# A change to a kernel

A Trainium2 kernel in Tile. Each change is traced through the code before it is run; then its result is given, and at the end why.

## The inputs

From the reference program:

~~~python
D_MODEL = 1024
BATCH = 1
SEQ = 1024
DEPTH = 2
GRID_W = 64
CTX_LEN = 256
N_MIXERS = 2
EXPAND = 2
D_INNER = EXPAND * D_MODEL
HG_HEAD_DIM = 128
HG_HEADS = D_INNER // HG_HEAD_DIM
HG_CHUNK = 32
N_HG_LAYERS = (DEPTH + 1) // 2
MLA_NOPE_DIM = 128
MLA_ROPE_DIM = 64
MLA_V_DIM = 128
MLA_HEADS = D_INNER // MLA_V_DIM
MLA_Q_RANK = D_MODEL // 4
MLA_KV_RANK = D_MODEL // 8
MLA_SCALE = (MLA_NOPE_DIM + MLA_ROPE_DIM) ** -0.5
N_MLA_LAYERS = DEPTH // 2
ROPE_THETA = 10000.0
ROPE_AXIS_DIM = MLA_ROPE_DIM // 2
Q_BLOCK = 128
NORM_EPS = 1e-6
kernel_name = "hybrid_hgrn2_mla_dit_trunk"
_drawn_inputs = setup_inputs
def setup_inputs(seed: int = 0) -> dict:
    key = jax.random.key(seed)
    ks = jax.random.split(key, 20)
    f32 = jnp.float32
    def w(k, shape, fan_in):
        return jax.random.normal(k, shape, f32) * fan_in ** -0.5
    def gain(k, shape):
        return 1.0 + 0.1 * jax.random.normal(k, shape, f32)
    mla_in = MLA_Q_RANK + MLA_KV_RANK + MLA_ROPE_DIM + D_INNER
    return {
        "x": jax.random.normal(ks[0], (BATCH, SEQ, D_MODEL), f32),
        "c": jax.random.normal(ks[1], (BATCH, D_MODEL), f32),
        "ctx": jax.random.normal(ks[2], (BATCH, CTX_LEN, D_MODEL), f32),
        "c_ctx": jax.random.normal(ks[3], (D_MODEL,), f32),
        "ada_w": w(ks[4], (DEPTH, D_MODEL, 3 * D_MODEL), D_MODEL),
        "ada_b": 0.02 * jax.random.normal(ks[5], (DEPTH, 3 * D_MODEL), f32),
        "norm_pre": gain(ks[6], (DEPTH, D_MODEL)),
        "norm_post": gain(ks[7], (DEPTH, D_MODEL)),
        "hg_w_in": w(ks[8], (N_HG_LAYERS, D_MODEL, 5 * D_INNER), D_MODEL),
        "hg_lb_logits": jax.random.normal(ks[9], (N_HG_LAYERS, 2, D_INNER), f32),
        "hg_o_norm": gain(ks[10], (N_HG_LAYERS, HG_HEAD_DIM)),
        "hg_w_out": w(ks[11], (N_HG_LAYERS, D_INNER, D_MODEL), D_INNER),
        "mla_w_in": w(ks[12], (N_MLA_LAYERS, D_MODEL, mla_in), D_MODEL),
        "mla_qa_norm": gain(ks[13], (N_MLA_LAYERS, MLA_Q_RANK)),
        "mla_w_qb": w(ks[14], (N_MLA_LAYERS, MLA_Q_RANK, MLA_HEADS * (MLA_NOPE_DIM + MLA_ROPE_DIM)), MLA_Q_RANK),
        "mla_kva_norm": gain(ks[15], (N_MLA_LAYERS, MLA_KV_RANK)),
        "mla_w_kvb": w(ks[16], (N_MLA_LAYERS, MLA_KV_RANK, MLA_HEADS * (MLA_NOPE_DIM + MLA_V_DIM)), MLA_KV_RANK),
        "mla_w_out": w(ks[17], (N_MLA_LAYERS, D_INNER, D_MODEL), D_INNER),
    }
def setup_inputs(seed=0):
    import zlib
    import numpy as np
    out = dict(_drawn_inputs(seed))
    spreads = {}
    factors = {'mla_qa_norm': 4.019}
    for name, (base, spread) in spreads.items():
        noise = np.random.default_rng([zlib.crc32(name.encode()), seed]).standard_normal(out[name].shape)
        drawn = base * np.exp(spread * noise) if base else spread * noise
        out[name] = __import__('jax').numpy.asarray(drawn.astype(out[name].dtype))
    for name, factor in factors.items():
        out[name] = (out[name] * factor).astype(out[name].dtype)
    return out
~~~

## The kernel

This version passes the check below. Parts that the changes do not touch are left out, as marked.

~~~python
from contextlib import ExitStack
from itertools import chain
import numpy as np
import concourse.bass as bass
import concourse.tile as tile
from concourse import mybir
F32 = mybir.dt.float32
F32R = mybir.dt.float32r
U8 = mybir.dt.uint8
AF = mybir.ActivationFunctionType
ALU = mybir.AluOpType
AX = mybir.AxisListType
PSUM = bass.MemoryType.PSUM
DRAM = bass.MemoryType.DRAM
P = 128
EPS = 1e-6
ROPE = 64
KVR = 128
QR = 256
def v32(ap):
    return ap.bitcast(F32)
def sub(base, off, dims):
    return bass.AP(
        tensor=base.tensor,
        offset=base.offset + off,
        ap=[list(base.ap[0])] + [list(d) for d in dims],
    )
class Net:
    def __init__(self, ctx, tc, a, dims):
        self.ctx, self.tc, self.nc, self.a = ctx, tc, tc.nc, a
        self.D, self.NH, self.NC, self.NL = dims
        self.KT = self.D // P
        self.NT = self.NC + self.NL
        self.DI = self.NH * P
        self.groups = [
            (g, min(4, self.NT - g)) for g in range(0, self.NT, 4)
        ]
        self.uid = 0
        self.qgs = [(b, min(4, self.NL - b)) for b in range(0, self.NL, 4)]
    def t(self, pool, shape, dt, tag, **kw):
        self.uid += 1
        return pool.tile(shape, dt, tag=tag, name=f"{tag}_{self.uid}", **kw)
# ... lines 43 to 58 left out
    def col(self, name):
        off, shape = VEC[name]
        n = int(np.prod(shape))
        v = self.vec[:, off : off + n]
        return v
    def rsq(self, pool, ss, n, width):
        nc = self.nc
        m = self.t(pool, [P, width], F32, "rsq_m")
        nc.gpsimd.tensor_scalar(m, ss, 1.0 / n, EPS, ALU.mult, ALU.add)
        nc.gpsimd.tensor_tensor(m, m, self.nhalf[:, :width], ALU.pow)
        return m
# ... lines 70 to 85 left out
    def silu_rows(self, pool, pp):
        nc, t, D, KT = self.nc, self.t, self.D, self.KT
        rows = []
        for s in range(2):
            r = t(pool, [P, D], F32, f"silu{s}")
            for h in range(0, KT, 4):
                n = min(4, KT - h)
                ps = t(pp, [P, 512], F32, "go"[s])
                nc.scalar.copy(r[:, h * P : (h + n) * P], self.spread(ps, self.csil[:, h : h + n, s]))
            rows.append(r)
        return rows
    def load_mask(self):
        nc = self.nc
        raw = self.t(self.wpool, [P, 5, P], F32, "raw")
        nc.sync.dma_start(raw, self.a["mask"])
        nc.vector.tensor_copy(self.mask, raw)
    def ada_tile(self, pool, wtag, rows, layer, n, streams):
        nc, t = self.nc, self.t
        w = t(pool, [P, self.D], F32, wtag)
        nc.sync.dma_start(w, self.a["ada_wT"][layer, n * P : (n + 1) * P, :])
        for i, s in enumerate(streams):
            dst = w if i == len(streams) - 1 else t(self.wpool, [P, self.D], F32, "raw")
            nc.vector.scalar_tensor_tensor(
                dst, w, 1.0, rows[s], ALU.mult, ALU.mult,
                accum_out=self.mod[:, layer, s, n : n + 1],
            )
    def ada_fix(self, layer, part, s):
        nc, KT = self.nc, self.KT
        v = lambda name: self.col(name).rearrange("p (l n) -> p l n", l=2)[:, layer]
        m = self.mod[:, layer, s, part * KT : (part + 1) * KT]
        nc.vector.tensor_add(m, m, v("ada_b")[:, part * KT : (part + 1) * KT])
        if part == 1:
            nc.vector.scalar_tensor_tensor(
                self.gain[:, layer, s], m, 1.0, v("norm_pre"), ALU.add, ALU.mult
            )
        if part == 2:
            nc.vector.tensor_mul(m, m, v("norm_post"))
    def ada_load(self, pool, k):
        for part in range(2):
            w = self.t(pool, [P, self.KT, P], F32, "adap" if (part, k) in ADA_PE else "ada")
            if (part, k) in ADA_PE:
                src = self.a["ada_nat"][part, k]
            else:
                n = part * self.KT + k
                src = self.a["ada_wT"][0, n * P : (n + 1) * P, :].rearrange("p (k c) -> p k c", c=P)
            self.nc.sync.dma_start(w, src)
            self.adas[part, k] = w
# ... lines 133 to 155 left out
    def silu_cols(self, pool):
        nc, t, KT = self.nc, self.t, self.KT
        cv = self.col("cvec").rearrange("p (s k) -> p k s", s=2)
        sg = t(pool, [P, KT, 2], F32, "csig")
        self.csil = t(pool, [P, KT, 2], F32, "csil")
        nc.scalar.activation(sg, cv, AF.Sigmoid)
        nc.vector.tensor_mul(self.csil, cv, sg)
        self.adas = {}
        self.bias1 = t(pool, [P, 2 * KT], F32, "bias1")
        nc.gpsimd.tensor_copy(self.bias1[:, :KT], self.col("ada_b")[:, :KT])
        nc.gpsimd.tensor_scalar(self.bias1[:, KT:], self.col("ada_b")[:, KT : 2 * KT], 1.0, None, ALU.add)
    def spread(self, ps, cols):
        n = cols.shape[1]
        for j in range(n):
            c = cols[:, j : j + 1].broadcast_to([P, P])
            self.nc.tensor.matmul(ps[:, j * P : (j + 1) * P], c, self.ident, start=True, stop=True)
        return ps[:, : n * P]
    def gate_row(self, pp, ptag, out, layer, s):
        KT = self.KT
        for h in range(0, KT, 4):
            n = min(4, KT - h)
            ps = self.t(pp, [P, 512], F32, ptag)
            row = self.spread(ps, self.mod[:, layer, s, 2 * KT + h : 2 * KT + h + n])
            self.nc.scalar.copy(out[:, h * P : (h + n) * P], row)
            yield
    def stream(self, tok):
        return 0 if tok < self.NC else 1
    def split(self, hi, lo, src, scale=None, eng=None):
        nc = self.nc
        if scale is not None:
            nc.scalar.activation(hi, src, AF.Copy, scale=scale)
            nc.vector.scalar_tensor_tensor(lo, src, scale, v32(hi), ALU.mult, ALU.subtract)
            return
        nc.scalar.copy(hi, src)
        (eng or nc.vector).tensor_tensor(lo, src, v32(hi), ALU.subtract)
# ... lines 191 to 227 left out
    def hidden(self, pool, pp, ptag, layer, g, xs, hh, hl, tag="h32", jtag="sqj", act=False, jpool=None):
        self.hidden_stats(pool, g, xs, jtag, act, jpool)
        for k in range(self.KT):
            self.hidden_k(pool, pp, ptag, layer, g, xs, hh, hl, k, tag, act)
    def mm3(self, ps, lh, ll, rh, rl, first, last):
        mm = self.nc.tensor.matmul
        mm(ps, lh, rh, start=first, stop=False)
        mm(ps, ll, rh, start=False, stop=False)
        mm(ps, lh, rl, start=False, stop=last)
    def pair(self, pool, shape, tag):
        lo = self.t(pool, shape, F32R, tag + "l")
        hi = self.t(pool, shape, F32R, tag + "h")
        return hi, lo
    def split_part(self, hi, lo, src, k):
        n = min(self.KT - k, max(1, self.KT // 2))
        sl = slice(k, k + n)
        raw = self.t(self.early, [P, n, P], F32, "wr")
        self.nc.sync.dma_start(raw, src[:, sl])
        self.split(hi[:, sl], lo[:, sl], raw)
    def load_split(self, pool, src, shape, tag, raws=None, eng=None):
        nc = self.nc
        hi, lo = self.pair(pool, shape, tag)
        step = max(1, 1024 // int(np.prod(shape[2:])))
        for k in range(0, shape[1], step):
            sl = slice(k, min(k + step, shape[1]))
            raw = self.t(raws or self.wpool, [P, sl.stop - k] + shape[2:], F32, "raw")
            nc.sync.dma_start(raw, src[:, sl])
            self.split(hi[:, sl], lo[:, sl], raw, eng=eng)
        return hi, lo
    def gates(self, h, m, ps, G, st, pool):
# ... lines 258 to 268 left out
        else:
            d = m - 1
            T, K = st["T"], st["K"]
# ... lines 272 to 294 left out
    def products(self, pp, st, G, lhs, rhs, lev):
# ... lines 296 to 301 left out
        A = st["A"]
# ... lines 303 to 305 left out
        elif lev >= 5:
            B = 1 << lev
# ... lines 308 to 312 left out
    def put(self, A, p3, lev):
        self.nc.vector.copy_predicated(A, self.mask[:, lev].unsqueeze(1).broadcast_to(list(A.shape)), p3)
# ... lines 315 to 330 left out
    def pair_products(self, pp, st, G, hi, lo):
        ps = self.t(pp, [P, 512], F32, "lv")
        parts = [(i, x) for i in range(2) for x in (hi, lo)]
        for n, (i, x) in enumerate(parts):
            self.nc.tensor.matmul(ps[:, :G], self.parity[:, i], x[:, i], start=n == 0, stop=n == 3)
        self.put(st["A"], ps[:, :G].rearrange("p (c t) -> p c t", t=P), 0)
    def levels(self, pool, pp, st, G):
# ... lines 338 to 340 left out
        XK, YK = st["K"][:, 0], st["K"][:, 1]
        XQ, YQ = st["QX"][:], st["QY"][:]
        T = st["T"]
        for lev in range(7):
            B = 1 << lev
            L = G // B
# ... lines 347 to 352 left out
            NK = t(pool, [P, G], F32, "KX") if lev < 6 else st["K"][:, 0]
            NQ = t(pool, [P, G], F32, f"QF{G}" if lev == 6 else "QX")
# ... lines 355 to 382 left out
            T = T2
            XK, XQ = NK[:] if lev < 6 else NK, NQ[:]
        st["KF"], st["KB"], st["QF"], st["QB"], st["T7"] = XK, YK, XQ, YQ, T
    def states(self, pool, pp, st, g, V, US):
        nc, t = self.nc, self.t
        c0, n = g
        NC, NT = self.NC, self.NT
# ... lines 390 to 414 left out
    def recur(self, sts, US):
        nc = self.nc
        NC, NT = self.NC, self.NT
# ... lines 418 to 432 left out
    def readout(self, h, pool, pp, st, g, V, Z, US, prev, yT):
# ... lines 434 to 446 left out
        for j in range(n):
            junk = t(pool, [P, P], mybir.dt.bfloat16, "ojunk")
            nc.scalar.activation(
                junk, o[:, j * P : (j + 1) * P], AF.Square, accum_out=ss[:, j : j + 1]
            )
        r = self.rsq(pool, ss[:, :n], P, n)
        on = t(pool, [P, 512], F32, "ev")
# ... lines 454 to 462 left out
    def load_qfb(self, wpool, h):
        return [
            self.load_split(wpool, self.a["w_qfbz"][h, :, m], [P, self.KT, P], "w")
            for m in range(3)
        ]
    def feed(self, pss, wq, g, hh, hl, k):
        sl = slice(g[0] * P, (g[0] + g[1]) * P)
        for ps, (wh, wl) in zip(pss, wq):
            self.mm3(ps, wh[:, k], wl[:, k], hh[:, k, sl], hl[:, k, sl], k == 0, k == self.KT - 1)
# ... lines 472 to 490 left out
    def hgrn(self, pool, wpool, pp, hh, hl, yT, wq0, ps0, side, late):
        nc, t, KT, a = self.nc, self.t, self.KT, self.a
        for h in range(self.NH):
            wq = wq0 if h == 0 else self.load_qfb(wpool, h)
            sts = []
            for c0, n in self.groups:
                G = n * P
# ... lines 498 to 515 left out
            V = V2[:, :, h % 2]
            wz = self.load_split(wpool, a["w_qfbz"][h, :, 3], [P, KT, P], "w")
            Z = t(pool, [P, self.NT * P], F32, "Z")
# ... lines 519 to 525 left out
            US = t(pool, [P, 2, self.NT, P], F32, "US")
# ... lines 527 to 532 left out
    def op_load(self, ypool, w, yT, k, tiles, keep=None, raws=None):
        nc, t, D = self.nc, self.t, self.D
        if keep is None:
            W = self.load_split(self.wpool, w[k], [P, 2, D // 2], "w", raws)
        elif k in keep:
            W = keep[k]
        else:
            own = len(keep) > W_BUFS["wl"]
            W = keep[k] = self.load_split(
# ... lines 542 to 550 left out
    def op_mm(self, acc, ld, j, k, first=None, last=None, only=(0, 1)):
        wh, wl, hi, lo = ld
        N = min(self.D, 512)
        first, last = k == 0 if first is None else first, k == self.NH - 1 if last is None else last
        sl = slice(j * P, (j + 1) * P)
        for b, ps in enumerate(acc):
            if b in only:
                bl = slice(b * N, (b + 1) * N)
                self.mm3(ps[:, :N], hi[:, sl], lo[:, sl], wh[:, bl], wl[:, bl], first, last)
    def op_run(self, groups, load, accs, done):
        NH = self.NH
        live = {}
# ... lines 563 to 580 left out
    def post_rms(self, pool, pss):
        nc, t = self.nc, self.t
        nb = len(pss)
        N = min(self.D, 512)
# ... lines 585 to 594 left out
    def post_out(self, pool, pss, x, gate, out):
        nc, t = self.nc, self.t
        N = min(self.D, 512)
        bls = [slice(b * N, (b + 1) * N) for b in range(len(pss))]
        r = self.post_rms(pool, pss)
        ys = []
        for ps, bl in zip(pss, bls):
            ys.append(t(pool, [P, 512], F32, "py"))
            nc.vector.tensor_tensor(ys[-1][:, :N], ps[:, :N], gate[:, bl], ALU.mult)
        for y, bl in zip(ys, bls):
            nc.vector.scalar_tensor_tensor(x[:, bl], y[:, :N], r[:, 0:1], x[:, bl], ALU.mult, ALU.add)
            nc.sync.dma_start(out[:, bl], x[:, bl])
    def post(self, pool, pss, x, gate, eng):
        nc, t = self.nc, self.t
        N = min(self.D, 512)
        r = self.post_rms(pool, pss)
        for b, ps in enumerate(pss):
            bl = slice(b * N, (b + 1) * N)
            y = t(pool, [P, 512], F32, "py")
            nc.vector.scalar_tensor_tensor(y[:, :N], ps[:, :N], r[:, 0:1], gate[:, bl], ALU.mult, ALU.mult)
            eng.tensor_tensor(x[:, bl], x[:, bl], y[:, :N], ALU.add)
# ... lines 616 to 676 left out
    def mla_rope(self, pool, zpool, pp, kp, a, st, qrD):
        nc, t, NL, NH = self.nc, self.t, self.NL, self.NH
        W = NH * ROPE
        N = min(512, W)
# ... lines 681 to 726 left out
    def attn_prep(self, pool, pp, a, st, qrD, zT, h, box):
        nc, t, NL = self.nc, self.t, self.NL
        LQ = NL * P
        wk = t(pool, [P, 4 * P], F32, "wk")
# ... lines 731 to 736 left out
        wv = t(pool, [P, P], F32, "wv32")
        wvh = t(pool, [P, P], F32R, "wvh")
        wvl = t(pool, [P, P], F32R, "wvl")
        nc.scalar.activation(wv, wk[:, 3 * P :], AF.Copy, scale=self.col("kva_norm"))
        self.split(wvh, wvl, wv)
        ps = t(pp, [P, 512], F32, G_TAG)
        for k in range(2):
# ... lines 744 to 773 left out
        for b, n in self.qgs:
# ... lines 775 to 779 left out
            yield
        box[h] = (qah, qal) + box["pair"][h % 2] + (wvh, wvl, z)
    def attn_scores(self, pool, pp, st, box, h, b, n, cell):
        nc, t, NT = self.nc, self.t, self.NT
        mm = nc.tensor.matmul
        N = n * P
# ... lines 786 to 789 left out
        sc = []
        m2 = t(pool, [P, 2, N], F32, "m2")
        for e in range(nb):
            m = min(2, NT - 2 * e)
# ... lines 794 to 799 left out
            sc.append((m, s))
            with self.tc.high_priority(offset=AT_PRIO):
                if e:
                    nc.vector.tensor_tensor(m2[:, :m], m2[:, :m], s[:, :m], ALU.max)
                else:
                    nc.vector.tensor_copy(m2[:, :m], s[:, :m])
            if e < nb - 1:
                yield
        mt = t(pp, [P, 2, 2 * P], F32, "mt")
        mf = m2[:, 0]
        with self.tc.high_priority(offset=AT_PRIO):
            if NT > 1:
                mf = t(pool, [P, N], F32, "mf")
                nc.vector.tensor_tensor(mf, m2[:, 0], m2[:, 1], ALU.max)
        yield
        for j in range(n):
            nc.tensor.transpose(mt[:, 0, j * P : (j + 1) * P], mf[:, j * P : (j + 1) * P], self.ident)
        mr = t(pool, [P, n], F32R, "mr")
        with self.tc.high_priority(offset=AT_PRIO):
            nc.vector.tensor_reduce(mr, mt[:, 0, :N].rearrange("p (j k) -> p j k", k=P), AX.X, ALU.max)
        yield
        for j in range(n):
            mm(
                mt[:, 1, j * P : (j + 1) * P], mr[:, j : j + 1].broadcast_to([P, P]), self.identr,
                start=True, stop=True,
            )
        with self.tc.high_priority(offset=AT_PRIO):
            nc.scalar.activation(rl[64:65, js], mt[64:65, 1, :N], AF.Copy, scale=-1.0)
        yield
        ps = []
        for e, (m, s) in enumerate(sc):
# ... lines 831 to 833 left out
            p = t(pool, [P, 2, N], F32, "p")
            with self.tc.high_priority(offset=EXP_PRIO):
                nc.scalar.activation(p[:, :m], s[:, :m], AF.Exp)
            ps.append((m, p))
# ... lines 838 to 841 left out
        if len(whole) > 1:
            l2 = t(pool, [P, 2, N], F32, "l2")
            add(l2, whole[0], whole[1], ALU.add)
            for p in whole[2:]:
                add(l2, l2, p, ALU.add)
        else:
            l2 = whole[0] if whole else None
        if l2 is not None:
            add(l, l2[:, 0], l2[:, 1], ALU.add)
        if ps[-1][0] == 1:
            last = ps[-1][1][:, 0]
            if l2 is None:
                nc.gpsimd.tensor_copy(l, last)
            else:
                add(l, l, last, ALU.add)
        cell["l"] = l
    def attn_split(self, pool, n, cell):
        if not cell or not cell["ps"]:
            return
        m, p = cell["ps"].pop(0)
        ph = self.t(pool, [P, 2, n * P], F32R, "ph")
        pl = self.t(pool, [P, 2, n * P], F32R, "pl")
        self.split(ph[:, :m], pl[:, :m], p[:, :m])
        cell["parts"].append((m, ph, pl))
    def attn_values(self, pool, pp, st, box, h, b, n, u, cell, yT):
        nc, t, NT = self.nc, self.t, self.NT
        N = n * P
        wvh, wvl, z = box[h][4:]
        acc = self.pv[:, u % 2]
        k = 0
        for m, ph, pl in cell["parts"]:
# ... lines 873 to 875 left out
            yield
        oh = t(pool, [P, N], F32R, "oh")
        ol = t(pool, [P, N], F32R, "ol")
        o32 = t(pool, [P, N], F32, "o32")
        nc.scalar.copy(o32, acc[:, :N])
        nc.scalar.copy(oh, o32)
        nc.gpsimd.tensor_tensor(ol, o32, v32(oh), ALU.subtract)
        yield
        ps = t(pp, [P, 512], F32, G_TAG)
        for j in range(n):
            nc.tensor.matmul(
                ps[:, 2 * P + j : 2 * P + j + 1], cell["l"][:, j * P : (j + 1) * P], self.ones, start=True, stop=True
            )
        self.mm3(ps[:, :N], wvh, wvl, oh, ol, True, True)
        rc = t(pool, [P, n], F32, "rc")
        nc.vector.reciprocal(rc, ps[:, 2 * P : 2 * P + n])
        row = self.lD[u : u + 1, :N]
        nc.sync.dma_start(row.rearrange("o (j p) -> p (o j)", p=P), rc)
        rb = t(pool, [P, N], F32, "rb")
        nc.sync.dma_start(rb, row.broadcast_to([P, N]))
        y = t(pool, [P, N], F32, "ya")
        nc.vector.tensor_tensor(y, ps[:, :N], z[:, b * P : b * P + N], ALU.mult)
        nc.gpsimd.tensor_tensor(y, y, rb, ALU.mult)
        nc.sync.dma_start(yT[h][:, b * P : b * P + N], y)
    def attend(self, pool, pp, a, st, qrD, zT, yT, box, tail):
        NL, NH = self.NL, self.NH
        self.pv = self.t(pp, [P, 2, 2 * P], F32, "pv")
        units = [(h, b, min(2, NL - b)) for h in range(NH) for b in range(0, NL, 2)]
        nb = -(-self.NT // 2)
        per = -(-NL // 2)
        prep = {}
        for h in range(1, NH):
            prep[h] = self.attn_prep(pool, pp, a, st, qrD, zT, h, box)
        low, old, was = None, None, None
        for u in range(len(units) + 1):
            cur, nxt, new, cell = None, None, None, None
            if u < len(units):
                h, b, n = units[u]
                cell = {}
                cur = self.attn_scores(pool, pp, st, box, h, b, n, cell)
                new = self.attn_values(pool, pp, st, box, h, b, n, u, cell, yT)
                nxt = prep.get(u // per + 1)
            for e in range(nb):
                if cur:
                    next(cur)
                elif e % 2 == 0:
                    next(tail, None)
                if was:
                    self.attn_split(pool, units[u - 1][2], was)
                if nxt and e in PREP_AT:
                    next(nxt, None)
            if nxt and u % per == per - 1:
                for _ in nxt:
                    pass
            for e in range(nb):
                if low:
                    next(low)
                if cur and e in MAX_AT:
                    next(cur)
            if low:
                next(low)
            if old:
                next(old, None)
            if cur:
                next(cur, None)
            old, low, was = low, new, cell
        next(tail, None)
        next(old, None)
        for _ in tail:
            pass
VEC = {}
def vec_layout(D, NH):
    KT = D // P
# ... lines 949 to 963 left out
def body(tc, a, out, dims):
    D, NH, NC, NL = dims
    NT = NC + NL
    with ExitStack() as ctx:
        net = Net(ctx, tc, a, dims)
        nc, t = net.nc, net.t
        cpool = ctx.enter_context(tc.tile_pool(name="cpool", bufs=1, reuse_waits="tile"))
        dpool = ctx.enter_context(tc.tile_pool(name="dpool", bufs=1, space=DRAM))
# ... lines 972 to 978 left out
        def load_x(x, tk):
            src = a["ctx"][tk * P : (tk + 1) * P] if tk < NC else a["x"][(tk - NC) * P : (tk - NC + 1) * P]
            nc.sync.dma_start(x, src)
        TP = lambda st_, name, bufs, **kw: st_.enter_context(
            tc.tile_pool(name=name, bufs=bufs, reuse_waits="tile", **kw)
        )
        wpool = Bufs(TP(ctx, "wpool", 1), W_BUFS)
        net.wpool = wpool
        hctx = ExitStack()
        hpool = TP(hctx, "hpool", 1)
        hshape = [P, net.KT, NT * P]
        hh, hl = t(hpool, hshape, F32R, "hh"), t(hpool, hshape, F32R, "hl")
        rctx = ExitStack()
        rpool = TP(rctx, "rpool", 1, side="right")
        gctx, p2 = ExitStack(), ExitStack()
        ga = TP(gctx, "hga", 2, space=PSUM)
        pp = Split(ga, {"g", "lv"}, TP(p2, "hgb", 2, space=PSUM))
        with ExitStack() as c1:
            pool = Bufs(TP(c1, "start", 1), START_BUFS)
            net.early = pool
            net.silu_cols(pool)
            g0, g1, rest = net.groups[0], net.groups[1:2], net.groups[2:]
            AH = min(5, net.KT)
            net.ada_load(pool, 0)
            rows = net.silu_rows(rpool, pp)
            xs = [t(pool, [P, D], F32, "x") for _ in range(g0[1])]
            for j, x in enumerate(xs):
                load_x(x, j)
            net.ada_load(pool, 1)
            net.bounds(pool)
            net.hidden_stats(pool, g0, xs)
            wq0 = [net.pair(wpool, [P, net.KT, P], "w") for m in range(3)]
            def part(i):
                for m, (hi, lo) in enumerate(wq0):
                    net.split_part(hi, lo, a["w_qfbz"][0, :, m], i)
            part(0)
            for k in range(2, AH):
                net.ada_load(pool, k)
            if net.KT > 1:
                part(net.KT // 2)
            ps0 = [[t(pp, [P, 512], F32, tag)[:, : g0[1] * P] for tag in ("g", "g", "o")]]
            xb = []
            for k in range(net.KT):
                if k + AH < net.KT:
                    net.ada_load(pool, k + AH)
                elif k + AH == net.KT:
                    for g in g1:
                        for j in range(g[1]):
                            xb.append(t(pool, [P, D], F32, ("ada", "adap")[j % 2]))
                            load_x(xb[-1], g[0] + j)
                for part in (1, 0):
                    net.ada_first(pool, pp, "lv", rows, part, k)
                net.hidden_k(pool, pp, "tp", 0, g0, xs, hh, hl, k, act=True)
                net.feed(ps0[0], wq0, g0, hh, hl, k)
                if k == max(0, net.KT - 3):
                    for g in g1:
                        net.hidden_stats(pool, g, xb)
            net.load_mask()
            for g in g1:
                ps0.append([t(pp, [P, 512], F32, tag)[:, : g[1] * P] for tag in B_TAGS])
                for k in range(net.KT):
                    net.hidden_k(pool, pp, "tp", 0, g, xb, hh, hl, k)
                    net.feed(ps0[1], wq0, g, hh, hl, k)
        todo = [(0, 2 * net.KT + k, (0, 1)) for k in range(net.KT)]
        todo += [(1, k, (0, 1)) for k in range(2 * net.KT)]
        todo += [(1, 2 * net.KT + k, (1,)) for k in range(net.KT)]
        yctx = ExitStack()
        with ExitStack() as c2:
            pool = Bufs(TP(c2, "hg", 1), HG_BUFS)
            share = -(-len(todo) // max(1, NH - 2))
            gates, rowgen = [], iter(())
            def side(h):
                nonlocal rowgen
                for layer, n, streams in todo[max(0, h - 1) * share : h * share]:
                    net.ada_tile(wpool, "raw", rows, layer, n, streams)
                if gates:
                    next(rowgen, None)
                elif h * share >= len(todo):
                    for layer, part, s in ((0, 2, 0), (0, 2, 1), (1, 0, 0), (1, 0, 1), (1, 1, 0), (1, 1, 1), (1, 2, 1)):
                        net.ada_fix(layer, part, s)
                    rctx.close()
                    gpool = TP(yctx, "gate", 1, side="right")
                    for s in range(2):
                        gates.append(t(gpool, [P, D], F32, f"gate{s}"))
                    rowgen = chain(*(net.gate_row(pp, "tp", gates[s], 0, s) for s in range(2)))
            def late():
                for g in rest:
                    x2 = t(pool, [P, g[1], D], F32, "US")
                    xs = [x2[:, j] for j in range(g[1])]
                    for j, x in enumerate(xs):
                        load_x(x, g[0] + j)
                    net.hidden(pool, pp, "tp", 0, g, xs, hh, hl, "ev", "raw", False, wpool)
            net.hgrn(pool, wpool, pp, hh, hl, yT0, wq0, ps0, side, late)
            for _ in rowgen:
                pass
            opg = [[0, 1]] + [list(range(i, min(i + 3, NT))) for i in range(2, NT, 3)]
            carve = Carve([t(hpool, hshape, F32R, tag) for tag in ("hh", "hl")])
            acc0 = [[t(ga, [P, 512], F32, tag) for _ in range(-(-D // 512))] for tag in ("g", "lv")]
            for k in range(NH):
                ld = net.op_load(carve, a["w_o"], yT0, k, opg[0])
                for j in range(2):
                    net.op_mm(acc0[j], ld, j, k)
        p2.close()
        zctx = ExitStack()
        zpool = TP(zctx, "zpool", 2)
        with ExitStack() as c3:
            pyp = Bufs(TP(c3, "py", 1), PY_BUFS)
            pool = Bufs(TP(c3, "po", 1), PO_BUFS)
            ob = TP(c3, "opb", 2, space=PSUM)
            xs = []
            hid = []
            def settle():
                for g, xs in hid:
                    net.hidden(pool, ga, "g", 1, (g[0], len(g)), xs, hh, hl, act=True)
                hid.clear()
            lead = min(PRE, NH - 3)
            def load(g, k):
                nonlocal hh, hl
                pre = g == opg[1] and k < lead
                if g == opg[1] and k == lead + 2:
                    hh, hl = t(hpool, hshape, F32R, "hh"), t(hpool, hshape, F32R, "hl")
                    settle()
                return net.op_load(carve if pre else pyp, a["w_o"], yT0, k, g, raws=None if pre else pyp)
            def done(tk, pss, g, end):
                x = t(pool, [P, D], F32, "x")
                load_x(x, tk)
                net.post(pool, pss, x, gates[net.stream(tk)], nc.gpsimd)
                if tk >= NC:
                    nc.sync.dma_start(x1[(tk - NC) * P : (tk - NC + 1) * P], x)
                xs.append(x)
                if end:
                    hid.append((g, list(xs)))
                    xs.clear()
                    if g != opg[0]:
                        settle()
            def accs(q, j):
                src, tag = ((ob, "ab"), (ob, "ac"), (ga, "lv"))[j]
                return [t(src, [P, 512], F32, tag) for _ in range(-(-D // 512))]
            for j in range(2):
                done(j, acc0[j], opg[0], j == 1)
            net.op_run(opg[1:], load, accs, done)
            zs = net.mla_z(zpool, wpool, ga, "lv", a, hh, hl, zT)
            for _ in range(Z_FIRST):
                next(zs, None)
        yctx.close()
        octx = ExitStack()
        mo = Bufs(TP(octx, "mo", 1, side="right"), {"pyr": 2, "pyl": 2, "pyh": 2})
        kctx = ExitStack()
        kpool = TP(kctx, "kpool", 1, side="right")
        st = {
            "vh": t(kpool, [P, NT, KVR], F32R, "vh"),
            "vl": t(kpool, [P, NT, KVR], F32R, "vl"),
            "kh": t(kpool, [P, NT * P], F32R, "kh"),
            "kl": t(kpool, [P, NT * P], F32R, "kl"),
            "kr": t(kpool, [P, NT * P], F32R, "kr"),
            "k5": t(kpool, [P, NT * P], F32R, "k5"),
            "qh": t(kpool, [P, 2, NL * P], F32R, "qh"),
            "ql": t(kpool, [P, 2, NL * P], F32R, "ql"),
        }
        nc.vector.memset(v32(st["k5"][64:]), 0.0)
        nc.vector.memset(v32(st["k5"][64:65]), 1.0)
        net.identr = t(kpool, [P, P], F32R, "identr")
        nc.vector.tensor_copy(net.identr, net.ident)
        net.ones = t(kpool, [P, 1], F32, "ones")
        nc.vector.memset(net.ones, 1.0)
        with ExitStack() as c4:
            pool = wp = Bufs(TP(c4, "mi", 1), MI_BUFS)
            pp = Split(ga, {"g"}, TP(c4, "mip", 2, space=PSUM))
            net.rope = t(wp, [P, NL, 3, ROPE // 2], F32, "rope")
            nc.sync.dma_start(net.rope, a["rope"])
            net.mla_in(pool, pp, wp, a, hh, hl, st)
            for _ in range(Z_MID):
                next(zs, None)
            for _ in net.mla_rope(pool, zpool, pp, wp, a, st, qrD):
                next(zs, None)
        actx = ExitStack()
        early = Bufs(TP(actx, "ae", 1, side="right"), AT_BUFS)
        ep = Bufs(TP(actx, "aep", 1, space=PSUM, side="right"), AT_PSUM)
        box = {}
        units = NH * -(-NL // 4) - Z_MID - Z_FIRST - NL * max(1, NH * ROPE // 512)
        for _ in range(max(0, units - Z_LAST)):
            next(zs, None)
        for _ in net.attn_prep(early, ep, a, st, qrD, zT, 0, box):
            pass
        for _ in zs:
            pass
        gctx.close()
        zctx.close()
        hctx.close()
        sctx = ExitStack()
        sp = TP(sctx, "atp", 4, space=PSUM)
        nb = -(-D // 512)
        accs = lambda pool, tag, m: [[t(pool, [P, 512], F32, tag) for _ in range(nb)] for _ in range(m)]
        mg = [[0, 1], [2, 3], [4, 5]] + [[j] for j in range(6, NL)]
        head = []
        def lead():
            head.extend(accs(sp, "s", 2))
            for k in range(K_LEAD if NH > K_LEAD else NH // 2):
                ld = net.op_load(mo, a["w_mo"], yT1, k, mg[0])
                for j in range(2):
                    net.op_mm(head[j], ld, j, k, k == 0, False)
                yield
        with ExitStack() as c5:
            pool = Split(early, EARLY, Bufs(TP(c5, "at", 1), AT_BUFS))
            pp = Split(ep, EARLY, sp)
            with tc.manual_schedule(engines=AT_ORDER):
                net.attend(pool, pp, a, st, qrD, zT, yT1, box, lead())
        actx.close()
        kctx.close()
        with ExitStack() as c6:
            kw = TP(c6, "kw", 1)
            raws = TP(c6, "raws", RAW_MO)
            ys = Bufs(TP(c6, "ys", 1), YS_BUFS)
            pool = Bufs(TP(c6, "po2", 1), PO_BUFS)
            ob = TP(c6, "ob2", 4, space=PSUM)
            gate = t(pool, [P, D], F32, "gate")
            for _ in net.gate_row(ob, "acc", gate, 1, 1):
                pass
            keep = {"pool": kw}
            def done(g, acc):
                for tk, pss in zip(g, acc):
                    x = t(raws, [P, D], F32, "raw")
                    nc.sync.dma_start(x, x1[tk * P : (tk + 1) * P])
                    net.post_out(pool, pss, x, gate, out[tk * P : (tk + 1) * P])
            k0 = K_LEAD if NH > K_LEAD else NH // 2
            ks = list(range(k0, NH)) + list(range(k0))
            for i, g in enumerate(mg):
                acc = accs(*((sp, "s") if i % 2 == 0 else (ob, "acc")), len(g)) if i else head
                run = ks if i else ks[: NH - k0]
                lds = []
                for k in run:
                    outer = len(keep) <= W_BUFS["wl"]
                    ld = net.op_load(ys if i else mo, a["w_mo"], yT1, k, g, keep, None if outer else raws)
                    if i == len(mg) - 1 and k in run[-3:]:
                        lds.append((ld, k))
                        continue
                    for j in range(len(g)):
                        net.op_mm(acc[j], ld, j, k, i > 0 and k == run[0], k == run[-1])
                with tc.manual_schedule(engines=AT_ORDER):
                    for b in range(len(acc[0])):
                        for ld, k in lds:
                            for j in range(len(g)):
                                net.op_mm(acc[j], ld, j, k, False, k == run[-1], (b,))
                done(g, acc)
        octx.close()
        sctx.close()
ADA_PE = {(0, 0), (1, 0), (1, 1), (1, 2), (1, 4), (1, 5), (1, 7)}
START_BUFS = {"wr": 3, "ada": 6, "adap": 4, "adaj": 1, "x": 4, "sqj": 1, "h32": 2, "rsq_m": 2, "ss": 2}
PY_BUFS = {"raw": 4, "pyl": 4, "pyh": 4, "pyr": 3}
PO_BUFS = {"x": 5, "h32": 2, "py": 2, "pjunk": 1, "sqj": 1, "rsq_m": 2, "ss": 2, "pss": 2}
PRE = 3
B_TAGS = ("o", "lv")
K_LEAD = 8
TWIN = lambda nc: nc.gpsimd.tensor_copy
RAW_MO = 4
YS_BUFS = {"pyr": 6, "pyl": 4, "pyh": 4}
W_BUFS = {"wl": 4, "wh": 4, "raw": 2}
MI_BUFS = {"wal": 3, "wah": 3, "t2": 1, "t3": 1, "kn": 2, "rsq_m": 2, "mss": 2, "ku": 1, "kw": 1}
AT_BUFS = {
    "qr": 1, "wk": 2, "qrh0": 2, "qrl0": 2, "qrh1": 2, "qrl1": 2, "p": 8, "ph": 7, "pl": 7,
    "m2": 2, "mf": 2, "mr": 2, "l2": 2, "l": 2, "rc": 2, "rb": 2, "wvh": 2, "wvl": 2, "ya": 2, "oh": 2, "ol": 2,
}
Z_FIRST = 3
Z_MID = 4
Z_LAST = 5
EARLY = {"wk", "qr", "za0", "wv32", "wvh", "wvl", "wqh", "wql", "qrh0", "qrl0", "pt", "pv", "mt", "s5"}
AT_PSUM = {"pt": 1, "pv": 1, "mt": 1, "s5": 1}
G_TAG = "pt"
PREP_AT = (1, 3)
MAX_AT = (2, 4)
AT_PRIO = 60
EXP_PRIO = 0
SCALE = float((128 + ROPE) ** -0.5)
AT_ORDER = {mybir.EngineType.PE}
HG_BUFS = {
    "q": 2, "K": 2, "KX": 2, "QX": 3, "QF512": 2, "QY512": 2, "A4": 2, "ev": 2,
    "rsq_m": 2, "oss": 2, "T7": 6, "ss": 1, "V": 1,
}
class Split:
    def __init__(self, first, tags, second):
        self.first, self.tags, self.second = first, tags, second
    def tile(self, shape, dt, tag, name, **kw):
        return (self.first if tag in self.tags else self.second).tile(shape, dt, tag=tag, name=name, **kw)
class Carve:
    def __init__(self, tiles):
        self.free = [x.rearrange("p a b -> p (a b)") for x in tiles]
    def tile(self, shape, dt, tag, name, **kw):
        n = int(np.prod(shape[1:]))
        i = 0 if self.free[0].shape[1] >= n else 1
        x, self.free[i] = self.free[i][:, :n], self.free[i][:, n:]
        return v32(x) if dt == F32 else x
class Bufs:
    def __init__(self, pool, bufs):
        self.pool, self.bufs = pool, bufs
    def tile(self, shape, dt, tag, name, **kw):
        return self.pool.tile(shape, dt, tag=tag, name=name, bufs=self.bufs.get(tag, 1), **kw)
def layouts(x, c, ctx, c_ctx, ada_w, ada_b, norm_pre, norm_post, hg_w_in, hg_lb_logits,
            hg_o_norm, hg_w_out, mla_w_in, mla_qa_norm, mla_w_qb, mla_kva_norm, mla_w_kvb,
            mla_w_out, grid_w=64, theta=10000.0):
    D = x.shape[-1]
    NL, NC = x.shape[1] // P, ctx.shape[1] // P
    KT = D // P
    DI = hg_w_out.shape[1]
    NH = DI // P
    f = np.float32
    cc = np.ascontiguousarray
    vec_layout(D, NH)
    cols = lambda v: np.asarray(v).reshape(-1, P).T
    vec = np.concatenate(
        [cols(v) for v in (ada_b, norm_pre, norm_post, hg_lb_logits[0], hg_o_norm, mla_qa_norm, mla_kva_norm, c_ctx, c)],
        axis=1,
    )
    W5 = hg_w_in[0].reshape(KT, P, 5, NH, P)
    w_qfbz = W5[:, :, [0, 2, 3, 4]].transpose(3, 1, 2, 0, 4)
    w_v = np.zeros((KT, P, -(-NH // 2) * 2, P), f)
    w_v[:, :, :NH] = W5[:, :, 1]
    w_v = w_v.reshape(KT, P, -1, 2 * P).transpose(2, 1, 0, 3)
    wi = mla_w_in[0].reshape(KT, P, -1)
    order = [slice(QR, QR + KVR), slice(QR + KVR, QR + KVR + ROPE), slice(0, QR)]
    w_a = np.concatenate([wi[:, :, o] for o in order], axis=-1).transpose(1, 0, 2)
    w_z = wi[:, :, QR + KVR + ROPE :].reshape(KT, P, NH, P).transpose(2, 1, 0, 3)
    qb = mla_w_qb[0].reshape(2, P, NH, P + ROPE)
    w_rope = qb[..., P:].transpose(1, 0, 2, 3).reshape(P, 2, NH * ROPE)
    w_qn = qb[..., :P].reshape(QR, NH, P).transpose(1, 2, 0)
    kvb = mla_w_kvb[0].reshape(KVR, NH, 2 * P)
    w_abs = np.concatenate(
        [w_qn, kvb[..., :P].transpose(1, 2, 0), kvb[..., P:].transpose(1, 0, 2)], axis=-1
    )
    s = np.arange(P)
    mask = np.zeros((P, 5, P), f)
    mask[:, 0] = s[:, None] // 2 == s[None] // 2
    for l in range(1, 5):
        B = 1 << l
        mask[:, l] = (s[:, None] // (2 * B) == s[None] // (2 * B)) & (s[:, None] // B != s[None] // B)
    n = np.arange(NL * P)
    half = ROPE // 4
    inv = f(theta) ** (-np.arange(0, ROPE // 2, 2, dtype=f) / f(ROPE // 2))
    row, col = (n // grid_w).astype(f), (n % grid_w).astype(f)
    ang = np.concatenate([row[:, None] * inv, col[:, None] * inv], axis=-1).astype(f)
    cos, sin = np.cos(ang).astype(f), np.sin(ang).astype(f)
    rope = np.stack([cos, -sin, sin], 1).reshape(NL, P, 3, ROPE // 2).transpose(1, 0, 2, 3)
    ins = dict(
        x=x[0], c=np.asarray(c).reshape(-1), ctx=ctx[0], c_ctx=c_ctx, ada_wT=ada_w.transpose(0, 2, 1),
        ada_nat=ada_w[0][:, : 2 * D].reshape(KT, P, 2, KT, P).transpose(2, 3, 1, 0, 4), vec=vec,
        ident=np.eye(P, dtype=f), mask=mask, rope=rope, w_qfbz=w_qfbz, w_v=w_v,
        w_o=hg_w_out[0].reshape(NH, P, 2, D // 2), w_a=w_a, w_z=w_z, w_rope=w_rope, w_abs=w_abs,
        w_mo=mla_w_out[0].reshape(NH, P, 2, D // 2),
    )
    return {k: cc(v) for k, v in ins.items()}, (D, NH, NC, NL)
def kernel(**inputs):
    import concourse.bacc as bacc
    from concourse.bass_utils import run_bass_kernel_spmd
    ins, dims = layouts(**{k: np.asarray(v) for k, v in inputs.items()})
    nc = bacc.Bacc("TRN2", target_bir_lowering=False, num_devices=1, dynamic_dma_scratch_size=1024)
    a = {
        k: nc.dram_tensor(f"in_{k}", v.shape, mybir.dt.from_np(v.dtype), kind="ExternalInput").ap()
        for k, v in ins.items()
    }
    D, NH, NC, NL = dims
    out = nc.dram_tensor("out", (NL * P, D), F32, kind="ExternalOutput").ap()
    with tile.TileContext(nc, schedule_with_timeline_sim=True) as tc:
        body(tc, a, out, dims)
    r = run_bass_kernel_spmd(nc, [{f"in_{k}": v for k, v in ins.items()}], core_ids=[0])
    return r.results[0]["out"].reshape(1, NL * P, D)
~~~

## The check

Each version is built for the chip and then run in the instruction-level simulator with its race detector on. The run must end, and the outputs must be finite and agree with the reference within bounds. A version can fail by a data race, a semaphore race, a deadlock, NaN or inf, wrong values, a read of memory that it has not written, or a refusal by the build. The simulator fills memory that was never written with NaN and refuses most reads of bytes that still belong to an earlier tile. Tile gives a tile its slot at its first write; tiles of one tag take their slots in the order in which the code first writes them, while other ready work may be reordered; a deadlock over slots is found when the kernel is built. The race detector takes semaphore waits and drains, with what follows from them, as order. Queue order serves between TensorE's matmuls and transposes, except in the row-tile case below; on another engine it does not order a compute instruction's write after an earlier compute instruction's read, whatever the distance. It also counts as data races, when nothing orders them, two engines on one PSUM bank and 32-partition quadrant, reads included; two matmuls from different row tiles of one tiling mode into one bank and quadrant; and two Pool instructions in which different Q7 cores both read or both write the same 16 partitions, the cores being counted from each operand's start partition. A wait on an engine's compute instruction covers its earlier compute instructions. Most reads of SBUF or PSUM bytes last written under another tensor's name are refused, padding included.

## Change 1, to the kernel above

~~~diff
--- before.py
+++ after.py
@@ -1181,7 +1181,7 @@
         with ExitStack() as c5:
             pool = Split(early, EARLY, Bufs(TP(c5, "at", 1), AT_BUFS))
             pp = Split(ep, EARLY, sp)
-            with tc.manual_schedule(engines=AT_ORDER):
+            with tc.manual_schedule(engines=AT_HAND):
                 net.attend(pool, pp, a, st, qrD, zT, yT1, box, lead())
         actx.close()
         kctx.close()
@@ -1250,6 +1250,7 @@
 EXP_PRIO = 0
 SCALE = float((128 + ROPE) ** -0.5)
 AT_ORDER = {mybir.EngineType.PE}
+AT_HAND = {mybir.EngineType.PE, mybir.EngineType.DVE, mybir.EngineType.Activation}
 HG_BUFS = {
     "q": 2, "K": 2, "KX": 2, "QX": 3, "QF512": 2, "QY512": 2, "A4": 2, "ev": 2,
     "rsq_m": 2, "oss": 2, "T7": 6, "ss": 1, "V": 1,
~~~

### Trace

1. The diff, in order. Hunk 1: `tc.manual_schedule(engines=AT_ORDER)` around `net.attend(...)` becomes `engines=AT_HAND`. Hunk 2: adds `AT_HAND` with PE, DVE and Activation; `AT_ORDER` (PE only) stays for the tail. No shape, bank, index, tag or buffer count changes. What changes is that VectorE and ScalarE instructions inside `attend` follow code order, so every tile first written by those engines takes its slot at that place in their queues.

2. Numbers. NL=8, NC=2, NT=10, NH=16. `units` holds 16 × 4 = 64 entries with n=2, N=256; `nb`=5, `per`=4. Iteration u runs scores(u), the splits of u-1, `low` = values(u-1), `old` = the last piece of values(u-2), then the exps of u.

3. Can fixed order by itself break data dependencies? Writers precede readers in code, and semaphores still come from tile accesses. A cycle needs a tag whose new tile is first written, in code, before the last reader of the tile whose slot it takes. Tags are checked for that.

4. `p` (8 slots): five are written at the end of iteration u; those of u-1 were read by `attn_split` earlier in iteration u. `ph`/`pl` (7): five are written in iteration u's first loop; the previous five were read by values(u-2) in iteration u-1. Both fit in code order.

5. `oh`/`ol` (2): written on the sixth `next(low)`, read one iteration later by `next(old)`. At iteration u, oh(u-1) is written while oh(u-2) still awaits its read, and oh(u-3) was read in u-1. Two slots suffice. `l` (2): l(u) is written by the last `next(cur)`, after `next(old)` has read l(u-2). It fits exactly.

6. `m2`, `mf`, `mr` (2 each) are consumed in their own iteration. For `mt` (1), transpose, reduce, broadcast and the `rl` activation follow each other in code. The score tiles are read by `AF.Exp` before the next unit's scores. The `head` accumulators under `s` are requested only when `cur` is None, at u=64, after the last exps. No cycle in these.

7. `wvh`/`wvl`: two slots in `early` (`"wvh": 2, "wvl": 2`), one pair per head. The writer is `self.split(wvh, wvl, wv)` in `attn_prep`: `nc.scalar.copy(hi, src)` on ScalarE, the subtraction on VectorE. The reader is `self.mm3(ps[:, :N], wvh, wvl, oh, ol, True, True)` in the final piece of `attn_values`.

8. When is each written? `nxt = prep.get(u // per + 1)`, so head 2's prep starts in iteration 4 at e=1 (`PREP_AT = (1, 3)`). Head 0 was prepared before the loop, head 1 during iterations 0 to 3. Head 2's pair therefore needs head 0's slots.

9. When is head 0's pair last read? Its last unit is u=3. values(3) is `new` in iteration 3, `low` in iteration 4 (five parts, then the `oh` piece), and `old` in iteration 5, where `next(old, None)` issues the `mm3`. That comes after both calls of prep in iteration 4 and both in iteration 5.

10. Could unseen yields delay the write past it? Lines 731 to 736 are left out, before the `wv` lines. Four yields among those six lines would be needed to move the split beyond iteration 5's e=3; the printed lines show none, and a single yield changes nothing.

11. Following the queues: ScalarE stops at head 2's `wvh` copy in iteration 4, waiting for PE's `mm3` in iteration 5. PE, also in code order, must first run the iteration 4 values matmuls on `ph` from the later `attn_split` calls. Those `scalar.copy` instructions stand behind the blocked copy. The `oh` copy that the `mm3` itself reads also stands behind it. ScalarE waits for PE and PE for ScalarE.

12. Does the earlier version meet it? There only PE is pinned; the ready splits, exps and `oh` copy may pass the waiting `wvh` copy, and head 2's values are not due until iteration 9. That freedom is what the change removes. The Trainium skill's TensorE page describes LDWEIGHTS being pulled ahead while matmuls stay in program order, which gives no escape.

13. The other places raise no data race, since the waits are still generated from accesses. The cycle over the `wvh` slots follows from the printed code order at head 2 and does not depend on timing. The forecast is a deadlock over slots, found when the kernel is built.

Verdict before the run: it deadlocks (chance of passing: 5 in 100).

### Result

The version deadlocked.

~~~text
DeadlockException: Deadlock detected!
Tile za0_4190_22503 (needed by I-22504, InstDMACopy from kernel.py::733) is waiting for a slot of tag 'za0' of pool 'ae' (bufs=1); all of that tag's slots are held by za0_4024_21651.
Tile qr_4486_23881 (needed by I-23882, InstDMACopy from kernel.py::736) is waiting for a slot of tag 'qr' of pool 'ae' (bufs=1); all of that tag's slots are held by qr_4191_22505.
Tile raw_6393_32786 (needed by I-32787, InstDMACopy from kernel.py::254) is waiting for a slot of tag 'raw' of pool 'wpool' (bufs=2); all of that tag's slots are held by raw_6373_32722, raw_6383_32754.
Tile za1_4341_23206 (needed by I-23207, InstDMACopy from kernel.py::733) is waiting for a slot of tag 'za1' of pool 'at' (bufs=1); all of that tag's slots are held by za1_4063_21908.
Tile wvh_4193_22508 (needed by I-22511, InstTensorCopy from kernel.py::189) is waiting for a slot of tag 'wvh' of pool 'ae' (bufs=2); all of that tag's slots are held by wvh_4027_21656, wvh_4065_21911.
Tile wk_4633_24576 (needed by I-24577, InstDMACopy from kernel.py::731) is waiting for a slot of tag 'wk' of pool 'ae' (bufs=2); all of that tag's slots are held by wk_4340_23204, wk_4484_23877.
Tile pt_4208_22554 (needed by I-22555, InstMatmult from kernel.py::762) is waiting for a slot of tag 'pt' of pool 'aep' (bufs=1); all of that tag's slots are held by pt_4195_22513.
If the tiles on a line above must be live at the same time, raise bufs= for their tag or give some of them another tag.
  line 1340, in kernel: with tile.TileContext(nc, schedule_with_timeline_sim=True) as tc:
~~~

## Trying a fix

Steps 7 to 11 found this fault. `wvh_4193` waits in pool `ae`, bufs=1 plus one: its two slots are held by `wvh_4027` and `wvh_4065`, heads 0 and 1. Preparation must begin after `next(old, None)` of `u % per == 1`; that also cures `wvl` without more SBUF.

~~~diff
--- before.py
+++ after.py
@@ -923,5 +923,5 @@
                 if was:
                     self.attn_split(pool, units[u - 1][2], was)
-                if nxt and e in PREP_AT:
+                if nxt and u % per > 1 and e in PREP_AT:
                     next(nxt, None)
             if nxt and u % per == per - 1:
~~~

Head 2's preparation now begins in iteration 6, after the `mm3` of iteration 5 has read head 0's `wvh` and `wvl`. The drain at `u % per == per - 1` still completes it before `scores(8)`. No tile or buffer is added. The risk is a second inverted slot order in left-out preparation lines; the printed tags show none, and preparation tiles are only written later than before. Chance of passing: 80 in 100.

The patched version passed the check.

The run confirms that delaying preparation ends the deadlock with PE, VectorE and ScalarE still pinned; the patched version was not run on a chip. The patch cures the fault, but the preparation's instructions on the three pinned engines no longer stand in the iterations that run the scores of each head's first two units. "bufs=1 plus one" is wrong: the message gives `wvh` bufs=2. "must begin after" is too strong: by the printed lines, moving only the `wv` split behind that call, or a third slot for `wvh` and `wvl` if SBUF has room, should also serve. Parts of the preparation are left out.

## Why change 1 failed

A tile takes its slot at its first write, and a pinned queue cannot pass a waiting write. That rule comes from the check's text, the code and the message. With only PE in `AT_ORDER`, ready splits, exps and the `oh` copy on ScalarE could pass the waiting copy, so the two slots were enough before the change.

On a chip. The build stops while the instructions are being ordered, so no program exists and nothing reaches a chip.

The trace in hindsight. The forecast was right, by the right cause. Steps 8, 9 and 11 decided it, and they hold. Step 11 is incomplete: it holds PE at the values matmuls on `ph`, while the message shows what is likely an earlier stop, the matmul I-22555 waiting for `pt_4208_22554`, with `pt_4195_22513` still held. Step 10 rested partly on left-out lines; its four yields recount correctly, since four calls come by u=5, e=3, and the message names the `wvh` copy itself. The patched version moves only the calls of preparation and keeps every slot count, so the counts of `p`, `ph`, `pl`, `oh`, `ol`, `l`, `m2` and `mt` suffice in that build. The other slot waits listed clear with it.

To carry over. When another engine is put under `manual_schedule`, check for each tag whether the new tile's first write comes, in code order, before the last reader of the tile whose slot it takes. Where it does, the build deadlocks if that reader waits, through its own queue or its operands, for something that stands behind the write. Count the slots across pipelined iterations, where `old` readers run two iterations after their scores.
